# A change to a kernel

A Trainium2 kernel in raw Bass. Each change is traced through the code before it is run; then its result is given, and at the end why.

## The inputs

From the reference program:

~~~python
D_MODEL = 1024
BATCH = 1
SEQ = 256
DEPTH = 2
GRID_W = 64
CTX_LEN = 256
N_MIXERS = 4
Q_BLOCK = 128
ROPE_BASE = 10000.0
EPS = 1e-6
ADA_CHUNKS = 6
RET_HEADS = 4
RET_DK = D_MODEL // RET_HEADS
RET_DV = 2 * RET_DK
RET_CHUNK = 128
DIFF_HEADS = 8
DIFF_DH = D_MODEL // (2 * DIFF_HEADS)
DIFF_DV = 2 * DIFF_DH
NA_HEADS = 16
NA_DH = D_MODEL // NA_HEADS
NA_WIN_H = 8
NA_WIN_W = 16
MLA_HEADS = 16
MLA_Q_RANK = 256
MLA_KV_RANK = 128
MLA_NOPE = 64
MLA_ROPE = 32
MLA_V = 64
MLA_QK = MLA_NOPE + MLA_ROPE
FFN_HIDDEN = -(-8 * D_MODEL // (3 * 256)) * 256
N_MIXERS_2 = 2
D_FF = 4 * D_MODEL
CONV_WIDTH = 31
CONV_DIM = D_MODEL
MLSTM_INNER = 2 * D_MODEL
MLSTM_HEADS = 4
MLSTM_HEAD_DIM = MLSTM_INNER // MLSTM_HEADS
QKV_CONV_WIDTH = 5
CHUNK = 128
N_A = (DEPTH + 1) // 2
N_B = DEPTH // 2
ALPHA = (2 * DEPTH) ** 0.25
BETA = (8 * DEPTH) ** -0.25
LN_EPS = 1e-5
_drawn_inputs = setup_inputs
def setup_inputs(seed=0):
    out = dict(first_inputs(seed))
    for name, value in second_inputs(seed + 1).items():
        if name != "x":
            out[name + "_2"] = value
    return out
def setup_inputs(seed=0):
    import zlib
    import numpy as np
    out = dict(_drawn_inputs(seed))
    spreads = {}
    factors = {'ret_norm_g': 8.0,
     'diff_q_norm_g': 8.0,
     'diff_k_norm_g': 8.0,
     'diff_lambda': 8.0,
     'diff_subln_g': 24.052,
     'ada_b_2': 2.995,
     'conv_b_pw1_2': 8.0,
     'conv_b_dw_2': 8.0,
     'conv_ln_g_2': 35.719,
     'conv_ln_b_2': 41.824,
     'conv_b_pw2_2': 22.635,
     'ml_b_conv_2': 8.0,
     'ml_b_o_2': 26.115,
     'ml_gn_g_2': 28.546,
     'ml_skip_2': 28.586}
    for name, (base, spread) in spreads.items():
        noise = np.random.default_rng([zlib.crc32(name.encode()), seed]).standard_normal(out[name].shape)
        drawn = base * np.exp(spread * noise) if base else spread * noise
        out[name] = __import__('jax').numpy.asarray(drawn.astype(out[name].dtype))
    for name, factor in factors.items():
        out[name] = (out[name] * factor).astype(out[name].dtype)
    return out
~~~

## The kernel

This version passes the check below. Parts that the changes do not touch are left out, as marked.

~~~python
import math
from contextlib import ExitStack
import numpy as np
import concourse.bass as bass
from concourse import mybir
P = 128
D = 1024
LAT = 256
CTX = 256
TOK = LAT + CTX
DC = D // P
GRID_W = 64
# ... lines 13 to 26 left out
ML_INNER, ML_HEADS, ML_DH, ML_TAPS = 2048, 4, 512, 5
# ... lines 28 to 33 left out
EPS, LN_EPS = 1e-6, 1e-5
# ... lines 35 to 65 left out
SLOTS = 4
# ... lines 67 to 79 left out
SHARED = {"conv_w_hi_done": ("decay_exp", RET_HEADS),
# ... lines 81 to 96 left out
          "lat_lo": ("ada_first3", 32),
          "c4_raw": ("d_exp", 32),
          "c4_hi": ("d_score", 32),
          "lat_sum": ("ada_first4", 32),
          "lat_centered": ("ada_first5", 32),
          "x_part": ("ada_first6", 32),
          "ctx_bank": ("ada_first7", 32),
          "g_diag": ("d_max", 32),
          "f1_raw": ("d_max", 33),
          "g_rows": ("d_p", 16),
          "g_copied": ("d_pt", 16),
          "x_turned": ("d_tr", 16),
          "zn_turned": ("d_tr", 17),
          "down_tok": ("d_pv", 16),
# ... lines 111 to 145 left out
def program(nc, weights, ada, c_rows_d, x_t, ctx2_t, vecs_d, consts_d, ret_rope_d, ret_decay_d, diff_tab_d, lam_d,
# ... lines 147 to 152 left out
    MUL, ADD, SUB, MAX, MIN = ALU.mult, ALU.add, ALU.subtract, ALU.max, ALU.min
    ctx = ExitStack()
    with ctx:
        base = (nc.sbuf_base + 31) // 32 * 32
        def at(name, shape, offset, dt=F32):
            return nc.alloc_sbuf_tensor_at(name, shape, dt, offset=base + offset)
        K = 1024
# ... lines 160 to 163 left out
        H_AT, ARENA, TMP_AT, CONST_AT = 64 * K, 96 * K, 192 * K, 202 * K
        HHI = at("h_hi", [P, DC, TOK], H_AT, F32R)
        HLO = at("h_lo", [P, DC, TOK], H_AT + 16 * K, F32R)
        TMP = at("tmp", [P, 2560], TMP_AT)
        IDENT = at("ident", [P, P], CONST_AT)
        ONES = at("ones", [P, P], CONST_AT + 512)
# ... lines 170 to 181 left out
        AREA_B, AREA_E, AREA_F = (ada_area("b", H_AT), ada_area("e", ARENA + 44 * K), ada_area("f", ARENA + 64 * K))
# ... lines 183 to 189 left out
        RET_MASK = at("ret_mask", [P, 2, 512], H_AT)
        RET_EXP = at("ret_exp", [P, 4, 512], H_AT + 4 * K)
        DECAY_D = at("ret_decay", [P, 2, 2, 512], H_AT + 12 * K)
        ATT = at("ret_att", [P, 6, LAT], H_AT + 20 * K)
        ON = at("ret_on", [P, 2, 512], H_AT + 26 * K)
        RSTAT = at("ret_stat", [P, 32], H_AT + 30 * K)
# ... lines 196 to 201 left out
        DQ = at("diff_q", [P, 8, LAT], ARENA)
        DK = at("diff_k", [P, 8, TOK], ARENA + 8 * K)
# ... lines 204 to 219 left out
        DCOL = at("diff_col", [P, 256], ARENA + 88 * K)
# ... lines 221 to 237 left out
        ZD = at("z_down", [P, 2, 2, 512], ARENA + 64 * K)
        LNROWS = at("ln_rows", [P, 4, 1024], ARENA + 72 * K)
        ZTOK = at("z_tok", [P, 2, 2, 512], ARENA + 88 * K)
        GDIAG = at("g_diag", [P, 2 * DC, P], H_AT + 16 * K)
        SPARE = at("h_spare", [P, DC, TOK], H_AT)
        ZCOLS = at("z_cols", [P, 64], H_AT + 31 * K)
# ... lines 244 to 254 left out
        MV = at("ml_v", [P, 4, 2048], H_AT)
        BO = at("ml_b_o", [P, 4096], ARENA + 64 * K)
        MOG = at("ml_o_grp", [P, 2, 2, 1024], ARENA + 80 * K)
        XCL = at("ml_xc_lat", [P, MLC, LAT], ARENA + 64 * K)
        MQ = at("ml_q", [P, MLC, LAT], ARENA + 80 * K)
        XC = at("ml_xc", [P, MLC, TOK], H_AT)
# ... lines 261 to 267 stand in the diff
        R_IN, R_PRE, R_LOG, R_EXP, R_ONE, R_LN, R_SUM, R_SEL = range(8)
        R_DIFF, R_NEG, R_ZERO, R_MAX, R_DIFF_BACK, R_COL_BACK = R_EXP, R_ONE, R_LN, R_IN, R_PRE, R_LOG
        MPTS = [[at("ml_p_f0", [P, 4, LAT], TMP_AT), at("ml_p_b0", [P, 4, LAT], TMP_AT + 4 * K)],
                [at("ml_p_f1", [P, 4, LAT], ARENA + 56 * K), at("ml_p_b1", [P, 4, LAT], ARENA + 60 * K)]]
# ... lines 272 to 276 left out
        M_PAD, M_ACC = TMP[:, 0:ML_IN], TMP[:, 520:520 + ML_OUT]
        COLS_AT = 4 * 512
        M_COLS, M_TRI = TMP[:, COLS_AT:COLS_AT + 48], TMP[:, COLS_AT + 256:COLS_AT + 512]
        M_DEN, M_NEG = TMP[:, COLS_AT + 48:COLS_AT + 52], TMP[:, COLS_AT + 52:COLS_AT + 56]
# ... lines 281 to 286 stand in the diff
        v_spill = nc.dram_tensor("v_spill", (P, 4, 2048), F32).ap()
        c_spill = nc.dram_tensor("c_spill", (P, 4, 1024), F32).ap()
        x_spill = nc.dram_tensor("x_spill", (P, DC, TOK), F32).ap()
        xc_spill = nc.dram_tensor("xc_spill", (P, MLC, LAT), F32).ap()
        o_spill = nc.dram_tensor("o_spill", (P, 2, 4096), F32).ap()
        o_by_head = o_spill.rearrange("p t (d h n) -> p t d h n", d=2, h=ML_HEADS)
        PS = [ctx.enter_context(nc.psum_tensor(f"bank{i}", [P, 512], F32)) for i in range(8)]
        sems = {}
        def S(name):
            held = SHARED[name][0] if name in SHARED else name
            if held not in sems:
                sems[held] = ctx.enter_context(nc.semaphore(held))
            return sems[held]
        def N(name, n):
            return (SHARED[name][1] if name in SHARED else 0) + n
# ... lines 302 to 308 left out
        STREAMS = ((0, slice(0, LAT)), (1, slice(LAT, TOK)))
# ... lines 310 to 342 left out
        DO_TURNS = ((4, (0,)), (5, (1,)), (6, (2, 3)), (7, (4, 5)), (4, (6, 7)))
# ... lines 344 to 438 left out
        def _(pool):
            pool.dma_start(VECS[:, :], vecs_d).then_inc(S("vecs_in"), 16)
            pool.dma_start(ONES[:, :], consts_d[1]).then_inc(S("consts_in"), 16)
# ... lines 442 to 461 left out
            for u in range(16):
                dst = DK[:, u, 0:LAT] if u < 8 else DQ[:, u - 8, :]
                pool.wait_ge(S("dqk_rot"), u + 1)
                own(pool.tensor_tensor(dst, dst, D_COS, MUL))
                pool.wait_ge(S("dqk_sin"), u + 1)
                pool.tensor_tensor(dst, dst, DRT[:, u % 2, :], ADD).then_inc(S("dqk_rope"), 1)
# ... lines 468 to 484 left out
            pool.dma_start(z_spill, MZ[:, :, :]).then_inc(S("z_spilled"), 16)
            pool.wait_ge(S("z_spilled"), 16)
# ... lines 487 to 500 left out
            pool.wait_ge(S("rows_done"), 1)
            pool.dma_start(tmp(4)[:, 256:512], consts_d[2:4].rearrange("a p n -> p a n")).then_inc(S("tri_in"), 16)
            pool.wait_ge(S("rb_copy"), 8)
            for g in range(2):
# ... lines 505 to 513 stand in the diff
            pool.dma_start(MZ2[:, :, :], z_spill).then_inc(S("z_back"), 16)
            for c in range(MLC):
                pool.wait_ge(S("ml_y_hi"), c + 1)
                pool.tensor_tensor(MYLO[:, c, :], tmp(c % 4, LAT), MYHI[:, c, :].bitcast(F32), SUB)\
                    .then_inc(S("ml_y_lo"), 1)
            pool.wait_ge(S("ml_y_raw"), MLC)
# ... lines 520 to 528 left out
        def _(pe):
            mm = nc.tensor.matmul
            def split_mm(out, lhs, rhs, start, stop):
                mm(out, lhs[0], rhs[0], start=start, stop=False)
                mm(out, lhs[0], rhs[1], start=False, stop=False)
                return mm(out, lhs[1], rhs[0], start=False, stop=stop)
# ... lines 535 to 552 left out
            def half_cols(ph, hi, lo, ready, ready_base, bank_left, j, tail, steps):
# ... lines 554 to 568 left out
                def end_chunk(st, c):
                    cols = STREAMS[st][1]
                    for k in range(n - tail, n):
                        last = split_mm(PS[4 * st + c // 2][:, STREAMS[c % 2][1]], w((g0 + k) % SLOTS, c * P, P),
                                        (hi[:, k, cols], lo[:, k, cols]), k == n - tail, k == n - 1)
# ... lines 574 to 585 left out
            def lat_square_sum(i, bank, j):
                pe.wait_ge(S("lat_sq"), N("lat_sq", DC * j + i + 1))
                mm(PS[bank][:, L_COLS], ONES[:, :], hbuf(i)[:, L_COLS], start=i == 0, stop=i == DC - 1)\
                    .then_inc(S("lat_used"), 1)
            def ctx_square_sum(q, i):
                pe.wait_ge(S("sq_done"), q * DC + i + 1)
                mm(PS[3][:, C_COLS], ONES[:, :], hbuf(i)[:, C_COLS], start=i == 0, stop=i == DC - 1)\
                    .then_inc(S("sq_used"), 1)
            def rms_steps(i, q, j):
# ... lines 595 to 598 left out
                elif i == DC - 1:
# ... lines 600 to 604 left out
            def ln_steps(i, j, xbase):
                if i == 1:
                    pe.wait_ge(S("lat_upd"), N("lat_upd", DC * (j + 1)))
                    for c in range(DC):
                        last = mm(PS[0][:, L_COLS], ONES[:, :], X[:, c, L_COLS], start=c == 0, stop=c == DC - 1)
                    last.then_inc(S("lat_sum"), 1)
                elif i >= 3:
                    lat_square_sum(i - 3, 1, j)
                if i == DC - 1:
                    for n in range(DC - 3, DC):
                        lat_square_sum(n, 1, j)
                    for c in range(DC):
                        pe.wait_ge(S("x_upd"), xbase + c + 1)
                        last = mm(PS[3][:, L_COLS], ONES[:, :], X[:, c, C_COLS], start=c == 0, stop=c == DC - 1)
# ... lines 619 to 623 left out
            def gemm_rows(ph, T, m, free, body=8, granted=0, upd0=None, half=None):
# ... lines 625 to 627 left out
                def tile(t, i, s):
                    slot, bank = (g0 + s) % SLOTS, s % 8
# ... lines 630 to 633 left out
                    for k in range(DC):
                        last = split_mm(PS[bank][:, 0:T], w(slot, k * P, P), (HHI[:, k, 0:T], HLO[:, k, 0:T]),
# ... lines 636 to 774 left out
            def dk_spread(h):
# ... lines 776 to 782 left out
                mm(PS[4][:, :], sel, DKLO[:, :], start=False, stop=True).then_inc(S("dk_spread"), 1)
            for t in range(16 + 2):
# ... lines 785 to 801 left out
                if 0 <= u < 16:
                    bank, n, c = (4, 4, u) if u < 8 else (5, 2, u - 8)
# ... lines 804 to 809 left out
                if 0 <= u < 16:
# ... lines 811 to 814 left out
                    mm(PS[6 + u % 2][:, 0:LAT], D_ROT, src, start=True, stop=True).then_inc(S("dqk_rot"), 1)
# ... lines 816 to 835 left out
            for u in range(16 + 3):
                if u < 16:
# ... lines 838 to 840 left out
                    for m in range(2):
                        part = slice(64 * m, 64 * (m + 1))
# ... lines 843 to 863 left out
            def do_turn(i):
                bank, heads = DO_TURNS[i]
# ... lines 866 to 1019 left out
            def up_bank_left(kind, t):
# ... lines 1021 to 1023 left out
                elif u >= MLC:
# ... lines 1025 to 1029 left out
            for n in range(LOOKAHEAD, COUNT["up"]):
# ... lines 1031 to 1033 left out
                if kind == "g":
                    jc, ih = t // 2, t % 2
                    for half in range(2):
                        bank = PS[4 + 2 * ih + half]
                        whi, wlo = w(slot, 512 * half, 512)
                        if jc < MLC - 1:
                            mm(bank[0:32, :], wg(jc, 32), whi, start=jc == 0, stop=False)
                            last = mm(bank[0:16, :], wg(jc, 16), wlo, start=False, stop=False)
                        else:
                            mm(bank[0:16, :], wg(jc, 16), wlo, start=False, stop=False)
                            last = mm(bank[0:32, :], wg(jc, 32), whi, start=False, stop=True)
# ... lines 1045 to 1051 left out
            for grp in range(2):
                def mv_free(b, grp=grp):
                    if grp and b == 0:
                        pe.wait_ge(S("v_done"), 8)
                    elif not grp and b < 4:
                        pe.wait_ge(S("z_free"), MLC - 4 + b + 1)
                    elif not grp and b < 6:
                        pe.wait_ge(S("g_copied_dve"), N("g_copied_dve", b - 3))
                    elif not grp:
# ... lines 1061 to 1064 left out
            for f in range(MLC):
                last = mm(PS[3][:, 32 * f:32 * f + 32], GSUM[0:32, f * P:(f + 1) * P], IDENT[0:32, 0:32],
                          start=True, stop=True)
            last.then_inc(S("g_turned"), 1)
            def gate_part(part, f):
                return X[:, part, LAT + 16 * f:LAT + 16 * f + 16]
            for f in range(MLC + 1):
# ... lines 1072 to 1078 left out
                if f:
                    pe.wait_ge(S("vt_done"), f)
                    last = mm(PS[0][0:16, :], gate_part(2, f - 1), tmp((f - 1) % 2), start=f == 1, stop=f == MLC)
                    last.then_inc(S("gate_mm"), 1)
            for grp in range(4):
                def mo_free(b, grp=grp):
                    if b == 0 and grp == 0:
                        pe.wait_ge(S("gate_acc"), 1)
                    elif b == 0 and grp >= 2:
# ... lines 1088 to 1091 left out
            for c in range(MLC):
                mm(PS[0][0:16, :], gate_part(0, c), XC[:, c, :], start=c == 0, stop=c == MLC - 1)\
# ... lines 1094 to 1096 left out
            for grp in range(2):
# ... lines 1098 to 1109 left out
                for c in range(DC):
                    mm(PS[0][0:16, :], gate_part(1, 8 * grp + c), MK[:, 8 * grp + c, :], start=c == 0, stop=c == DC - 1)\
                        .then_inc(S("gate_mm"), 1)
                pe.wait_ge(S("gate_acc"), 3 + grp)
            for g in range(2):
                mm(PS[6 + g][0:36, :], vec("gate_sel", 36 * g, 36)[0:16, :], tmp(4)[0:16, :], start=True, stop=True)\
# ... lines 1116 to 1134 left out
            def ml_scores(h):
                if h >= 2:
                    pe.wait_ge(S("ml_p"), 4 * (h - 1))
                for j in range(4):
                    for d in range(4):
                        last = mm(PS[2 * (h % 2) + j // 2][:, (j % 2) * LAT:(j % 2 + 1) * LAT],
# ... lines 1141 to 1144 left out
            for d in range(2):
                part = slice(32 * d, 32 * d + 4)
                for j in range(6):
                    if d:
                        row = ROWS[part, R_DIFF_BACK if j < 4 else R_COL_BACK, (j % 4) * P:(j % 4 + 1) * P]
                    else:
                        a = (CTX if j < 2 or j >= 4 else 0) + (j % 2) * P
                        row = ROWS[part, R_DIFF if j < 4 else R_NEG, a:a + P]
                    last = mm(PS[4 + 3 * d][:, (d * 6 + j) * 4:(d * 6 + j) * 4 + 4], row, IDENT[part, part],
# ... lines 1154 to 1156 left out
            for h in range(ML_HEADS):
                for d in range(2):
                    part = slice(32 * d, 32 * d + 4)
                    row = ROWS[part, R_COL_BACK, LAT:2 * LAT] if d else ROWS[part, R_MAX, CTX:TOK]
# ... lines 1161 to 1163 left out
                    mm(PS[5 + n % 2][:, 0:LAT], ROWS[part, R_SEL, h * P:(h + 1) * P], row,
# ... lines 1165 to 1170 left out
            for h in range(ML_HEADS):
# ... lines 1172 to 1174 left out
                if h >= 2:
                    pe.wait_ge(S("ml_h_done"), 4 * (h - 1))
                for n, (d, t, keys) in enumerate(parts):
                    for i, j in enumerate(keys):
                        last = mm(PS[4 + h % 2][:, n:n + 1], MPT(h, d)[:, j, t * P:(t + 1) * P], ONES[:, 0:1],
                                  start=i == 0, stop=i == len(keys) - 1)
                last.then_inc(S("ml_den"), 1)
                for n, (d, t, keys) in enumerate(parts):
                    m = 4 * h + n
                    if m >= 2:
                        pe.wait_ge(S("ml_h_done"), m - 1)
                    for i, j in enumerate(keys):
                        last = mm(PS[6 + n % 2][:, :], MPT(h, d)[:, j, t * P:(t + 1) * P],
                                  MV2[:, j, 512 * h:512 * (h + 1)], start=i == 0, stop=i == len(keys) - 1)
# ... lines 1189 to 1201 stand in the diff
                last.then_inc(S("hn_tr"), 1)
# ... lines 1203 to 1211 stand in the diff
                pe.wait_ge(S("w_lo_done"), g0 + s + 1)
                pe.wait_ge(S("ml_y_lo"), 2 * s + 2)
                for t in range(2):
                    if s == 0:
# ... lines 1216 to 1238 left out
        def _(act):
            def f(out, in_, func, **kw):
                return nc.scalar.activation(out, in_, func, **kw)
# ... lines 1242 to 1254 left out
            def std(q, T, bank, ln=0):
                act.wait_ge(S("sq_used"), DC * (q + 1))
                f(tmp(2, T), PS[bank][:, 0:T], ACT.Sqrt, scale=1.0 / D, bias=vec("eps", ln)).then_inc(S("std_done"), 1)
            def squares(q, T, z, ready, ready_base, bank=0):
# ... lines 1259 to 1263 left out
                f(CELL[:, 1:2], ONES[:, 0:1], ACT.Sqrt)
                std(q, T, bank, 1 if bank else 0)
            def h_hi(m, T, shift):
                for c in range(DC):
                    act.wait_ge(S("raw_done"), m * DC + c + 1)
                    for st, cols in STREAMS[:T // LAT]:
                        last = f(HHI[:, c, cols], hbuf(c)[:, cols], ACT.Identity, bias=shift(c, st))
# ... lines 1271 to 1281 left out
            def lat_root(bank, j, ln):
                act.wait_ge(S("lat_used"), N("lat_used", DC * (j + 1)))
                f(tmp(2)[:, L_COLS], PS[bank][:, L_COLS], ACT.Sqrt, scale=1.0 / D, bias=vec("eps", ln))\
                    .then_inc(S("lat_std"), 1)
            def ctx_root(q, ln):
                act.wait_ge(S("sq_used"), DC * (q + 1))
                f(tmp(2)[:, C_COLS], PS[3][:, C_COLS], ACT.Sqrt, scale=1.0 / D, bias=vec("eps", ln))\
                    .then_inc(S("std_done"), 1)
            def lat_h_hi(c, j, shift):
                act.wait_ge(S("lat_raw"), N("lat_raw", DC * j + c + 1))
                f(HHI[:, c, L_COLS], hbuf(c)[:, L_COLS], ACT.Identity, bias=shift(c, 0)).then_inc(S("lat_hi"), 1)
            def ctx_h_hi(m, shift):
                for c in range(DC):
                    act.wait_ge(S("raw_done"), m * DC + c + 1)
                    f(HHI[:, c, C_COLS], hbuf(c)[:, C_COLS], ACT.Identity, bias=shift(c, 1)).then_inc(S("h_hi_done"), 1)
            def rms_halves(q, m, j, x0, shift):
# ... lines 1298 to 1301 left out
                f(CELL[:, 1:2], ONES[:, 0:1], ACT.Sqrt)
# ... lines 1303 to 1315 left out
            def ln_halves(ph, q, m, j, ln, shift):
                for c in range(DC):
                    lat_square(c, c, j, "lat_centered", DC * (j - 2) + c + 1)
                f(CELL[:, 1:2], ONES[:, 0:1], ACT.Sqrt)
# ... lines 1320 to 1333 left out
            def log_sigmoid(q, a, e, u, l, weights=None):
# ... lines 1335 to 1337 left out
                f(e, a, ACT.Exp, scale=-1.0).then_inc(S("ls_exp"), 1)
# ... lines 1339 to 1383 left out
            for h in range(RET_HEADS):
# ... lines 1385 to 1388 left out
                for t in range(4):
                    n = 4 * h + t
                    st = 16 * (t % 2)
                    act.wait_ge(S("ret_var"), n + 1)
                    f(RSTAT[:, st + 9:st + 10], RSTAT[:, st + 8:st + 9], ACT.Sqrt).then_inc(S("ret_std"), 1)
                    act.wait_ge(S("ret_nmr"), n + 1)
                    if n >= 2:
                        act.wait_ge(S("on_t_done"), n - 1)
                    f(ON[:, t % 2, :], PS[3 + t][:, :], ACT.Identity, scale=RSTAT[:, st + 10:st + 11],
                      bias=RSTAT[:, st + 11:st + 12]).then_inc(S("on_done"), 1)
# ... lines 1399 to 1407 left out
            def ffn(layer, T, q, m, x0):
# ... lines 1409 to 1430 left out
                for t in range(FFN_C):
                    hi_ahead("ffn1_out", t, t)
                    c = t - CTX2_AT
                    if 0 <= c < DC:
                        act.wait_ge(S("c4_raw"), N("c4_raw", c + 1))
                        f(HHI[:, c, C_COLS], hbuf(c)[:, C_COLS], ACT.Identity, bias=shift(c, 1)).then_inc(S("c4_hi"), 1)
            ffn(0, TOK, 1, 1, 0)
            rms_halves(2, 2, 1, 8, shifts(1, 0))
            for t in range(16):
# ... lines 1440 to 1445 left out
                dst = DK[:, t, :] if t < 8 else DQ[:, t - 8, :]
                f(dst, PS[t % 4][:, 0:T], ACT.Copy, scale=vec("diff_k_g" if t < 8 else "diff_q_g"))\
                    .then_inc(S("dqk_raw"), 1)
                if t == 8:
                    act.wait_ge(S("dqk_var"), 1)
                    f(D_KR, D_KR, ACT.Sqrt).then_inc(S("dqk_std"), 1)
# ... lines 1452 to 1455 left out
            f(D_QR, D_QR, ACT.Sqrt).then_inc(S("dqk_std"), 1)
# ... lines 1457 to 1463 left out
            for u in range(16 + 4):
                if u < 16:
                    for m in range(2):
# ... lines 1467 to 1471 left out
                        f(DE[:, u % 2, m, :], PS[2 * (u % 2) + m][:, :], ACT.Exp, scale=D_QR[:, q:q + 1],
                          bias=DCOL[:, col:col + 1], accum_out=(D_S0, D_S1)[m][:, u:u + 1]).then_inc(S("d_exp"), 1)
# ... lines 1474 to 1488 left out
            f(D_VAR, D_VAR, ACT.Sqrt).then_inc(S("d_std"), 1)
            for i, (bank, heads) in enumerate(DO_TURNS):
                act.wait_ge(S("d_turned"), N("d_turned", i + 1))
                n = len(heads)
                f(DOHI[:, heads[0]:heads[0] + n, :].rearrange("p h n -> p (h n)"), PS[bank][:, 0:n * LAT], ACT.Copy,
                  scale=DCOL[:, 1:2]).then_inc(S("do_hi_done"), 1)
# ... lines 1495 to 1498 left out
            def conv_diag(p):
                if p >= 2:
                    act.wait_ge(S("conv_pe_done"), p - 1)
                for j in range(PE_TAPS[p]):
                    tap = p * CONV_W + CONV_W - PE_TAPS[p] + j
                    f(CDHI[:, p % 2, j, :], IDENT[:, :], ACT.Copy, scale=vec("w_dw", tap))
                    last = f(CDLO[:, p % 2, j, :], IDENT[:, :], ACT.Copy, scale=WDLO[:, tap:tap + 1])
                last.then_inc(S("conv_diag_done"), 1)
            act.wait_ge(S("conv_w_lo_done"), N("conv_w_lo_done", 1))
            for t in range(16):
# ... lines 1509 to 1512 left out
                if t % 2 == 0:
# ... lines 1514 to 1516 left out
                    f(tmp(3 + p % 2), PS[3 * (p % 2)][:, :], ACT.Sigmoid, bias=vec("b_pw1", 8 + p))\
# ... lines 1518 to 1526 left out
            for c in range(DC):
# ... lines 1528 to 1530 left out
                own(f(tmp(c % 2), CZ[:, c, :], ACT.Silu, scale=vec("conv_ln_g", c), bias=vec("conv_ln_b", c)))
                f(HHI[:, c, :], tmp(c % 2), ACT.Copy).then_inc(S("cz_hi_done"), 1)
            weights_only("pw2", 1)
            def mlp(j, T, q, m, ln):
# ... lines 1535 to 1537 left out
                for n, (ph, ph_out, done) in enumerate(MLP_PARTS[j]):
# ... lines 1539 to 1555 left out
                f(CELL[:, 1:2], ONES[:, 0:1], ACT.Sqrt)
                for t in range(2):
                    act.wait_ge(S("tok_var"), N("tok_var", t + 1))
                    f(ZCOL[:, t, 2:3], ZCOL[:, t, 1:2], ACT.Sqrt, bias=vec("eps", 1)).then_inc(S("tok_std"), 1)
            mlp(0, TOK, 5, 5, 1)
            for n in range(COUNT["up"]):
# ... lines 1562 to 1572 left out
                elif kind == "z":
# ... lines 1574 to 1590 left out
            def x_conv(k):
                act.wait_ge(S("mconv_done"), k + 1)
                f(XC[:, k, 0:LAT], M_ACC[:, 0:LAT], ACT.Silu, bias=vec("ml_b_conv", k))
                f(XC[:, k, LAT:TOK], M_ACC[:, ML_CTX:ML_CTX + CTX], ACT.Silu, bias=vec("ml_b_conv", k))\
# ... lines 1595 to 1647 left out
            for h in range(1, ML_HEADS):
                for d in range(2):
                    ml_exps(h, d)
            act.wait_ge(S("ml_scores_done"), ML_HEADS)
            for g in range(2):
                for c in range(DC):
# ... lines 1654 to 1674 stand in the diff
            for t in range(COUNT["down"] - 2):
                hi_ahead("down", t, t)
                if t < 5:
                    y_hi(6 + 2 * t)
                    y_hi(7 + 2 * t)
            def down_root(t):
                act.wait_ge(S("down_var"), N("down_var", t + 1))
                f(ZCOL[:, t, 2:3], ZCOL[:, t, 1:2], ACT.Sqrt, bias=vec("eps", 1)).then_inc(S("down_std"), 1)
            def down_normed(t):
                act.wait_ge(S("down_nmr"), N("down_nmr", t + 1))
                f(ZD[:, t, 1, :], ZD[:, t, 1, :], ACT.Identity, scale=ZCOL[:, t, 3:4], bias=ZCOL[:, t, 0:1])\
# ... lines 1686 to 1690 left out
            def first_features(g):
                act.wait_ge(S("zn_turned"), N("zn_turned", g // 2 + 1))
                for c in (2 * g, 2 * g + 1):
                    f(FRAW[0][:, c, :], turned(0, c), ACT.Identity, scale=fused_gain(c), bias=fused_shift(c, 0))
                    last = f(HHI[:, c, 0:P], turned(0, c), ACT.Identity, scale=fused_gain(c), bias=fused_shift(c, 0))
# ... lines 1696 to 1711 left out
        def _(dve):
# ... lines 1713 to 1757 left out
            def inverse_std(q, T):
                dve.wait_ge(S("std_done"), q + 1)
                own(V.reciprocal(tmp(2, T), tmp(2, T)))
            def modulate(m, T, scale, shift, normed=True):
                for c in range(DC + 1):
                    if c < DC:
                        if c >= 4:
                            dve.wait_ge(S("h_lo_done"), m * DC + c - 3)
                        for st, cols in streams(T):
                            if normed:
                                last = V.scalar_tensor_tensor(hbuf(c)[:, cols], X[:, c, cols], scale(c, st),
                                                              tmp(2)[:, cols], MUL, MUL)
                            else:
                                last = V.tensor_scalar(hbuf(c)[:, cols], X[:, c, cols], scale(c, st), None, MUL)
                        last.then_inc(S("raw_done"), 1)
                    g = c - 1
                    if g >= 0:
                        dve.wait_ge(S("h_hi_done"), m * DC + g + 1)
                        for st, cols in streams(T):
                            last = V.scalar_tensor_tensor(HLO[:, g, cols], hbuf(g)[:, cols], shift(g, st),
                                                          HHI[:, g, cols].bitcast(F32), ADD, SUB)
# ... lines 1779 to 1781 left out
            def residual(ph, T, layer, gate, x0):
                for o in range(DC):
                    bank_ready(dve, ph, o)
                    for st, cols in streams(T):
                        last = V.scalar_tensor_tensor(X[:, o, cols], PS[o][:, cols], mod(layer, gate, o, st),
                                                      X[:, o, cols], MUL, ADD)
                    last.then_inc(S("x_upd"), 1)
                dve.wait_ge(S("x_upd"), x0 + DC)
            def part_residual(ph, layer, gate, tail):
                for o in range(DC):
# ... lines 1792 to 1795 left out
                    for st, cols in STREAMS:
                        last = V.scalar_tensor_tensor(X[:, o, cols], PS[o][:, cols], mod(layer, gate, o, st),
                                                      X[:, o, cols], MUL, ADD)
                    last.then_inc(S("x_part"), 1)
            def half_residual(c, st, layer, gate):
                cols = STREAMS[st][1]
                return V.scalar_tensor_tensor(X[:, c, cols], PS[4 * st + c // 2][:, STREAMS[c % 2][1]],
                                              mod(layer, gate, c, st), X[:, c, cols], MUL, ADD)
# ... lines 1804 to 1812 left out
            def lat_inverse(j):
                dve.wait_ge(S("lat_std"), N("lat_std", j + 1))
                own(V.reciprocal(tmp(2)[:, L_COLS], tmp(2)[:, L_COLS]))
            def ctx_inverse(q):
                dve.wait_ge(S("std_done"), q + 1)
                own(V.reciprocal(tmp(2)[:, C_COLS], tmp(2)[:, C_COLS]))
            def lat_raw(c, j, scale):
                if c >= 4:
                    dve.wait_ge(S("lat_lo"), N("lat_lo", DC * j + c - 3))
                V.scalar_tensor_tensor(hbuf(c)[:, L_COLS], X[:, c, L_COLS], scale(c, 0), tmp(2)[:, L_COLS], MUL, MUL)\
# ... lines 1823 to 1827 left out
            def ctx_modulate(m, scale, shift):
                for c in range(DC + 1):
                    if c < DC:
                        if c >= 4:
                            dve.wait_ge(S("h_lo_done"), m * DC + c - 3)
                        V.scalar_tensor_tensor(hbuf(c)[:, C_COLS], X[:, c, C_COLS], scale(c, 1), tmp(2)[:, C_COLS],
# ... lines 1834 to 1991 left out
            def ret_stats(h, t):
# ... lines 1993 to 1998 left out
                V.tensor_scalar(RSTAT[:, st + 8:st + 9], RSTAT[:, st + 7:st + 8], EPS, None, ADD)\
                    .then_inc(S("ret_var"), 1)
                dve.wait_ge(S("ret_std"), n + 1)
                own(V.reciprocal(RSTAT[:, st + 10:st + 11], RSTAT[:, st + 9:st + 10]))
                V.scalar_tensor_tensor(RSTAT[:, st + 11:st + 12], RSTAT[:, st + 6:st + 7], -1.0,
                                       RSTAT[:, st + 10:st + 11], MUL, MUL).then_inc(S("ret_nmr"), 1)
# ... lines 2005 to 2036 left out
            def ffn(layer, T, q, m, x0):
# ... lines 2038 to 2068 left out
                else:
                    tiles(dve, COUNT[ph], 8, tile)
                    rows_back(5)
                    scale, shift = mods(2, 0)
# ... lines 2073 to 2091 left out
                    for c in range(DC):
# ... lines 2093 to 2100 left out
                        V.tensor_scalar(hbuf(c)[:, L_COLS], X[:, c, L_COLS], scale(c, 0), None, MUL).then_inc(S("raw_done"), 1)
# ... lines 2102 to 2108 left out
            for t in range(16 + 2):
# ... lines 2110 to 2131 left out
                if t == 9:
                    dve.wait_ge(S("dqk_std"), 1)
                    V.reciprocal(D_KR, D_KR).then_inc(S("dk_rstd"), 1)
# ... lines 2135 to 2194 left out
            def do_lo(i):
                bank, heads = DO_TURNS[i]
                n = len(heads)
                part = slice(heads[0], heads[0] + n)
# ... lines 2199 to 2274 left out
            def norm_gains(g, b, j, layer, first):
                a = layer * 2 * ADA_TILES
                sc, sh = (MOD[:, a + 2 * DC * k:a + 2 * DC * (k + 1)] for k in (first + 1, first))
                gain, bias = vec(g, 8 * j, DC), vec(b, 8 * j, DC)
# ... lines 2279 to 2302 left out
            def tok_var(t):
                V.bn_aggr(ZCOL[:, t, 0:2], ZSTAT[:, t, :]).then_inc(S("tok_var"), 1)
# ... lines 2305 to 2326 left out
            def mlp_residual(t, half):
                z, cols = ZD[:, t, half, :], slice(512 * half, 512 * half + 512)
                own(V.scalar_tensor_tensor(z, z, ALPHA, LNROWS[:, 0, cols], MUL, MUL))
                own(V.scalar_tensor_tensor(z, LNROWS[:, 1, cols], ALPHA, z, MUL, ADD))
            def down_norm(t):
                tok_sum(ZD, 0, t, 1, turned(t, 1))
                tok_stats(ZD, t, 1)
                V.bn_aggr(ZCOL[:, t, 0:2], ZSTAT[:, t, :]).then_inc(S("down_var"), 1)
# ... lines 2335 to 2341 left out
            def down_features():
                for g in range(2):
                    part = slice(4 * g, 4 * g + 4)
                    dve.wait_ge(S("f0_hi"), N("f0_hi", 2 * g + 2))
                    V.tensor_tensor(HLO[:, part, 0:P], FRAW[0][:, part, :], HHI[:, part, 0:P].bitcast(F32), SUB)
                for g in range(5):
# ... lines 2348 to 2354 left out
                    if g:
                        part = slice(2 * g - 2, 2 * g)
# ... lines 2357 to 2435 left out
            for n in range(COUNT["up"]):
# ... lines 2437 to 2449 left out
                elif kind == "z" and t >= DC:
# ... lines 2451 to 2477 left out
            def conv_chunk(k):
                for dst, cols in ((2, slice(0, LAT)), (ML_CTX + 2, slice(LAT, TOK))):
                    last = V.tensor_tensor(M_PAD[:, dst:dst + LAT], XMHI[:, k, cols].bitcast(F32),
                                           XMLO[:, k, cols].bitcast(F32), ADD)
# ... lines 2482 to 2484 left out
                for j in range(ML_TAPS):
# ... lines 2486 to 2488 left out
                    elif j < ML_TAPS - 1:
# ... lines 2490 to 2535 left out
            for g, dst in ((0, R(R_IN)), (1, R(R_PRE))):
                V.tensor_copy(dst[:, 0:CTX], PS[6 + g][0:36, LAT:TOK])
                own(V.tensor_copy(dst[:, CTX:TOK], PS[6 + g][0:36, 0:LAT]))
                last = V.tensor_copy(dst[BACK, :], PS[6 + g][BACK, ::-1])
# ... lines 2540 to 2567 left out
            def ml_args(h):
                if h >= 2:
                    dve.wait_ge(S("ml_num"), 4 * (h - 1))
# ... lines 2571 to 2589 left out
            def ml_out(h):
                den = PS[4 + h % 2][:, 0:4]
                exp_m = M_COLS.rearrange("p (d j h) -> p d j h", d=2, j=6)[:, :, 4:6, h]
                dve.wait_ge(S("ml_den"), h + 1)
                own(V.tensor_scalar(M_NEG, den, -1.0, None, MUL))
                own(V.tensor_tensor(M_DEN, den, M_NEG, MAX))
                own(V.tensor_tensor(M_DEN.rearrange("p (d t) -> p d t", d=2), M_DEN.rearrange("p (d t) -> p d t", d=2),
# ... lines 2597 to 2622 stand in the diff
            ml_args(1)
            dve.wait_ge(S("exp_m_done"), 1)
            for h in range(ML_HEADS):
                ml_probs(h)
                if h:
# ... lines 2628 to 2642 stand in the diff
                y = tmp(c % 4, LAT)
                if c >= 4:
                    dve.wait_ge(S("ml_y_lo"), c - 3)
                dve.wait_ge(S("hn_tr"), c + 1)
                V.scalar_tensor_tensor(y, PS[4 + c % 4][:, 0:LAT], vec("gn_g", c), XCL[:, c, :], MUL, ADD)\
# ... lines 2648 to 2654 stand in the diff
                if t < 5:
                    y_chunk(6 + 2 * t)
                    y_chunk(7 + 2 * t)
                if t == 5:
# ... lines 2659 to 2678 left out
def _constants():
# ... lines 2680 to 2687 left out
    for par, ang in enumerate(_rope_angles(RET_DK // 4)):
# ... lines 2689 to 2704 left out
    sel = np.zeros((36, ML_HEADS * P), f32)
    for d in range(2):
        sel[32 * d:32 * d + ML_HEADS] = np.repeat(np.eye(ML_HEADS, dtype=f32), P, axis=1)
# ... lines 2708 to 2724 left out
def kernel(**inputs):
# ... lines 2726 to 2760 left out
    for h in range(ML_HEADS):
# ... lines 2762 to 2765 left out
    named = {
# ... lines 2767 to 2788 left out
        "eps": np.broadcast_to(np.array([[EPS, LN_EPS]], f32), (P, 2)),
# ... lines 2790 to 2810 left out
~~~

## The check

Each version is built for the chip and then run in the instruction-level simulator with its race detector on. The run must end, and the outputs must be finite and agree with the reference within bounds. A version can fail by a data race, a semaphore race, a deadlock, NaN or inf, wrong values, a read of memory that it has not written, or a refusal by the build. The simulator fills memory that was never written with NaN and refuses most reads of bytes that still belong to an earlier tile. The race detector takes semaphore waits and drains, with what follows from them, as order. Queue order serves between TensorE's matmuls and transposes, except in the row-tile case below; on another engine it does not order a compute instruction's write after an earlier compute instruction's read, whatever the distance. It also counts as data races, when nothing orders them, two engines on one PSUM bank and 32-partition quadrant, reads included; two matmuls from different row tiles of one tiling mode into one bank and quadrant; and two Pool instructions in which different Q7 cores both read or both write the same 16 partitions, the cores being counted from each operand's start partition. A wait on an engine's compute instruction covers its earlier compute instructions. Most reads of SBUF or PSUM bytes last written under another tensor's name are refused, padding included.

## Change 1, to the kernel above

~~~diff
--- before.py
+++ after.py
@@ -261,7 +261,9 @@
         MK = at("ml_k", [P, MLC, TOK], H_AT)
         MV2 = at("ml_v2", [P, 4, 2048], ARENA)
         MH = at("ml_h", [P, 2, 2048], ARENA + 32 * K)
-        MO2 = at("ml_o2", [P, 2, 2, 512], ARENA + 48 * K)
+        MO2S = [at("ml_o2", [P, 2, 2, 512], ARENA + 48 * K), at("ml_o2_third", [P, 2, 2, 512], H_AT)]
+        def MO2(h):
+            return MO2S[h == 2]
         ROWS = at("ml_rows", [36, 8, 512], ARENA + 64 * K)
         XR = at("x_split", [P, DC, TOK], 48 * K, F32R)
         GSUM = at("ml_g_sum", [32, 2048], ARENA + 80 * K)
@@ -281,6 +283,8 @@
         GN_STATS, GN_AGGR = TMP[:, COLS_AT + 64:COLS_AT + 112], TMP[:, COLS_AT + 112:COLS_AT + 128]
         GN_VAR, GN_RSTD = TMP[:, COLS_AT + 128:COLS_AT + 136], TMP[:, COLS_AT + 136:COLS_AT + 144]
         GN_NMR = TMP[:, COLS_AT + 144:COLS_AT + 152]
+        def gn_part(cols, heads):
+            return cols.rearrange("p (t h) -> p t h", t=2)[:, :, heads[0]:heads[-1] + 1]
         LG = TMP[:, COLS_AT + 40:COLS_AT + 48]
         LS_RET = [TMP[:, COLS_AT + 8 * i:COLS_AT + 8 * i + 8] for i in range(5)]
         z_spill = nc.dram_tensor("z_spill", (P, MLC, LAT), F32).ap()
@@ -505,9 +509,11 @@
                 pool.wait_ge(S(f"o_spilled{g}"), 32)
             pool.wait_ge(S("ml_cols_copy"), 1)
             for h in range(ML_HEADS):
-                if h:
-                    pool.wait_ge(S("head_done"), 2 * h)
-                pool.dma_start(MO2[:, :, :, :], o_by_head[:, :, :, h, :])\
+                if h == 1:
+                    pool.wait_ge(S("head_done"), 2)
+                elif h == 3:
+                    pool.wait_ge(S("head_done"), 4)
+                pool.dma_start(MO2(h)[:, :, :, :], o_by_head[:, :, :, h, :])\
                     .then_inc(S("o_back"), 16)
             pool.dma_start(XCL[:, :, :], xc_spill).then_inc(S("xcl_back"), 16)
             pool.wait_ge(S("ml_scores_done"), ML_HEADS)
@@ -1189,13 +1195,12 @@
                     last.then_inc(S("ml_num"), 1)
                 if h + 2 < ML_HEADS:
                     ml_scores(h + 2)
-            pe.wait_ge(S("g_diag"), N("g_diag", 1))
-            for n, bank in enumerate((0, 2, 1, 3)):
-                mm(PS[bank][:, :], ONES[:, :], GDIAG[:, 4 * n:4 * n + 4, :].rearrange("p c n -> p (c n)"),
-                   start=True, stop=True).then_inc(S("g_rows"), 1)
             def turn_h(f):
+                pe.wait_ge(S("hn_done"), 6 if f < 12 else 8)
                 if f >= 4:
                     pe.wait_ge(S("ml_y_done"), f - 3)
+                elif f >= 2:
+                    pe.wait_ge(S("ml_h_done"), 13 + f)
                 for t in range(2):
                     last = nc.tensor.transpose(PS[4 + f % 4][:, t * P:(t + 1) * P], MH[:, t, f * P:(f + 1) * P],
                                                IDENT[:, :])
@@ -1203,9 +1208,14 @@
             g0, n_half = FIRST["down"], MLC // 2
             def down_block(half, s, t):
                 return tok_block("down", MYHI, MYLO, half, s, t, s == n_half - 1)
-            pe.wait_ge(S("hn_done"), 8)
-            for f in range(4):
+            for f in range(3):
                 turn_h(f)
+            pe.wait_ge(S("g_diag"), N("g_diag", 1))
+            for n, bank in enumerate((0, 2, 1, 3)):
+                mm(PS[bank][:, :], ONES[:, :], GDIAG[:, 4 * n:4 * n + 4, :].rearrange("p c n -> p (c n)"),
+                   start=True, stop=True).then_inc(S("g_rows"), 1)
+                if n == 1:
+                    turn_h(3)
             for s in range(n_half):
                 for f in range(4 + 2 * s, min(6 + 2 * s, MLC)):
                     turn_h(f)
@@ -1654,21 +1664,31 @@
                     last = f(GDIAG[:, DC * g + c, :], IDENT[:, :], ACT.Copy, scale=mod(3, (2, 5)[g], c, 0))
             last.then_inc(S("g_diag"), 1)
             f(CELL[:, 1:2], ONES[:, 0:1], ACT.Sqrt)
-            act.wait_ge(S("ret_var"), 17)
-            f(GN_VAR, GN_VAR, ACT.Sqrt).then_inc(S("ret_std"), 1)
-            act.wait_ge(S("ret_nmr"), 17)
-            for h in range(ML_HEADS):
-                z = MH[:, 0, 512 * h:512 * (h + 1)]
-                f(z, z, ACT.Identity, scale=GN_RSTD[:, h:h + 1], bias=GN_NMR[:, h:h + 1]).then_inc(S("hn_done"), 1)
+            def gn_root(q, heads):
+                act.wait_ge(S("ret_var"), 17 + q)
+                var = gn_part(GN_VAR, heads)
+                f(var, var, ACT.Sqrt).then_inc(S("ret_std"), 1)
+            def gn_normed(q, heads):
+                act.wait_ge(S("ret_nmr"), 17 + q)
+                for h in heads:
+                    z = MH[:, 0, 512 * h:512 * (h + 1)]
+                    f(z, z, ACT.Identity, scale=GN_RSTD[:, h:h + 1], bias=GN_NMR[:, h:h + 1]).then_inc(S("hn_done"), 1)
+            gn_root(0, range(3))
+            gn_normed(0, range(3))
             def copy_gate_row(n):
                 act.wait_ge(S("g_rows"), N("g_rows", n + 1))
                 f(gate_row(n // 2, n % 2), halves(PS[(0, 2, 1, 3)[n]][:, :]), ACT.Copy).then_inc(S("g_copied"), 1)
             def y_hi(c):
                 act.wait_ge(S("ml_y_raw"), c + 1)
                 f(MYHI[:, c, :], tmp(c % 4, LAT), ACT.Copy).then_inc(S("ml_y_hi"), 1)
+            y_hi(0)
+            y_hi(1)
             for n in range(2):
                 copy_gate_row(n)
-            for c in range(6):
+            gn_root(1, range(3, 4))
+            y_hi(2)
+            gn_normed(1, range(3, 4))
+            for c in range(3, 6):
                 y_hi(c)
             for n in range(2, 4):
                 copy_gate_row(n)
@@ -2597,26 +2617,41 @@
                                     exp_m, MAX))
                 own(V.reciprocal(M_DEN, M_DEN))
                 dve.wait_ge(S("o_back"), 16 * (h + 1))
-                for d in range(2):
-                    for t in range(2):
-                        n = 2 * d + t
-                        dst = MH[:, t, 512 * h:512 * (h + 1)] if d == 0 else MO2[:, t, 1, :]
-                        dve.wait_ge(S("ml_num"), 4 * h + n + 1)
-                        V.scalar_tensor_tensor(dst, PS[6 + n % 2][:, :], M_DEN[:, n:n + 1], MO2[:, t, d, :], MUL, MUL)\
-                            .then_inc(S("ml_h_done"), 1)
+                def part(n):
+                    d, t = n // 2, n % 2
+                    dst = MH[:, t, 512 * h:512 * (h + 1)] if d == 0 else MO2(h)[:, t, 1, :]
+                    dve.wait_ge(S("ml_num"), 4 * h + n + 1)
+                    V.scalar_tensor_tensor(dst, PS[6 + n % 2][:, :], M_DEN[:, n:n + 1], MO2(h)[:, t, d, :], MUL, MUL)\
+                        .then_inc(S("ml_h_done"), 1)
+                for n in range(3):
+                    part(n)
+                dve.wait_ge(S("ml_h_done"), 4 * h + 3)
+                ml_head_stats(h, 0)
+                part(3)
+                if h + 1 < ML_HEADS:
+                    ml_last_stats(h)
+            def ml_head_stats(h, t):
+                r, hs = t * ML_HEADS + h, MH[:, t, 512 * h:512 * (h + 1)]
+                V.tensor_tensor(hs, hs, MO2(h)[:, t, 1, :], ADD).then_inc(S("head_done"), 1)
+                dve.wait_ge(S("head_done"), 2 * h + t + 1)
+                own(V.bn_stats(GN_STATS[:, 6 * r:6 * r + 6], hs))
+                own(V.bn_aggr(GN_AGGR[:, 2 * r:2 * r + 2], GN_STATS[:, 6 * r:6 * r + 6]))
+            def ml_last_stats(h):
                 dve.wait_ge(S("ml_h_done"), 4 * h + 4)
-                for t in range(2):
-                    hs = MH[:, t, 512 * h:512 * (h + 1)]
-                    V.tensor_tensor(hs, hs, MO2[:, t, 1, :], ADD).then_inc(S("head_done"), 1)
-                for t in range(2):
-                    r = t * ML_HEADS + h
-                    dve.wait_ge(S("head_done"), 2 * h + t + 1)
-                    last = V.bn_stats(GN_STATS[:, 6 * r:6 * r + 6], MH[:, t, 512 * h:512 * (h + 1)])
-                own(last)
-                for t in range(2):
-                    r = t * ML_HEADS + h
-                    last = V.bn_aggr(GN_AGGR[:, 2 * r:2 * r + 2], GN_STATS[:, 6 * r:6 * r + 6])
-                own(last)
+                ml_head_stats(h, 1)
+            def gn_var(heads):
+                V.tensor_scalar(gn_part(GN_VAR, heads), gn_part(GN_AGGR[:, 1:16:2], heads), LN_EPS, None, ADD)\
+                    .then_inc(S("ret_var"), 1)
+            def gn_rstd(q, heads):
+                dve.wait_ge(S("ret_std"), 17 + q)
+                own(V.reciprocal(gn_part(GN_RSTD, heads), gn_part(GN_VAR, heads)))
+                V.scalar_tensor_tensor(gn_part(GN_NMR, heads), gn_part(GN_AGGR[:, 0:16:2], heads), -1.0,
+                                       gn_part(GN_RSTD, heads), MUL, MUL).then_inc(S("ret_nmr"), 1)
+            def gn_normed(q, heads):
+                dve.wait_ge(S("ret_nmr"), 17 + q)
+                for h in heads:
+                    z, r = MH[:, 1, 512 * h:512 * (h + 1)], ML_HEADS + h
+                    V.tensor_scalar(z, z, GN_RSTD[:, r:r + 1], GN_NMR[:, r:r + 1], MUL, ADD).then_inc(S("hn_done"), 1)
             ml_args(0)
             dve.wait_ge(S("tri_in"), 16)
             dve.wait_ge(S("rb_copy"), 8)
@@ -2628,15 +2663,10 @@
                     ml_out(h - 1)
                     if h + 1 < ML_HEADS:
                         ml_args(h + 1)
+            gn_var(range(3))
+            gn_rstd(0, range(3))
+            gn_normed(0, range(3))
             ml_out(ML_HEADS - 1)
-            V.tensor_scalar(GN_VAR, GN_AGGR[:, 1:16:2], LN_EPS, None, ADD).then_inc(S("ret_var"), 1)
-            dve.wait_ge(S("ret_std"), 17)
-            own(V.reciprocal(GN_RSTD, GN_VAR))
-            V.scalar_tensor_tensor(GN_NMR, GN_AGGR[:, 0:16:2], -1.0, GN_RSTD, MUL, MUL).then_inc(S("ret_nmr"), 1)
-            dve.wait_ge(S("ret_nmr"), 17)
-            for h in range(ML_HEADS):
-                z, r = MH[:, 1, 512 * h:512 * (h + 1)], ML_HEADS + h
-                V.tensor_scalar(z, z, GN_RSTD[:, r:r + 1], GN_NMR[:, r:r + 1], MUL, ADD).then_inc(S("hn_done"), 1)
             dve.wait_ge(S("z_back"), 16)
             dve.wait_ge(S("xcl_back"), N("xcl_back", 16))
             def y_chunk(c):
@@ -2648,7 +2678,14 @@
                     .then_inc(S("ml_y_done"), 1)
                 dve.wait_ge(S("ml_y_done"), c + 1)
                 V.tensor_tensor(y, y, MZ2[:, c, :], MUL).then_inc(S("ml_y_raw"), 1)
-            for c in range(6):
+            y_chunk(0)
+            y_chunk(1)
+            ml_last_stats(ML_HEADS - 1)
+            gn_var(range(3, 4))
+            y_chunk(2)
+            gn_rstd(1, range(3, 4))
+            gn_normed(1, range(3, 4))
+            for c in range(3, 6):
                 y_chunk(c)
             for t in range(COUNT["down"] - 2):
                 lo_ahead("down", t, t)
~~~

### Trace

1. The hunks, in the diff's order.
 - Layout: `MO2` becomes `MO2(h)`. Heads 0, 1 and 3 use `ml_o2` (ARENA+48K); head 2 uses the new `ml_o2_third` (H_AT, 2·2·512·4 = 8 KiB).
 - `gn_part`: a `[P,2,len]` view of the 8-column and strided norm statistics.
 - Pool: `o_back` DMAs for heads 0..3; `head_done` waits only before heads 1 (2) and 3 (4).
 - PE: `turn_h` gains `hn_done` and `ml_h_done` waits; the GDIAG matmuls (banks 0, 2, 1, 3) move behind `turn_h(0..2)`.
 - ACT: norm split into heads 0-2 and head 3; `y_hi` and `copy_gate_row` reordered.
 - DVE: `ml_out` split into `part`, `ml_head_stats`, `ml_last_stats`; norm in two rounds; `y_chunk(0..2)` interleaved.

2. Does `ml_o2_third` land on live bytes? `MK` is `[P, MLC, TOK]` at H_AT, 2 KiB a chunk, so the new tensor covers chunks 0..3. With 16 chunks and 4 heads, these belong to head 0. The head 2 DMA is issued after Pool passes `pool.wait_ge(S("head_done"), 2)`, so head 0's numerators are finished, and those matmuls stand behind its scores on PE. `GDIAG` starts at H_AT+16K, beyond the 8 KiB. The `MZ2` definition is left out, so its overlap is not judged. The DMA writes the bytes under the new name before `MO2(h)[:, t, d, :]` reads them. No fault in the printed lines.

3. Is `ml_o2` overwritten early? Head 1's DMA waits `head_done` ≥ 2: both additions of head 0 are over. Head 3's waits 4: both additions of head 1 are over, and these are the last readers of `MO2(1)`. The buffer reuse is ordered.

4. Does the earlier `XCL` load hurt? Pool formerly passed `head_done` 6 before it; now 4. `XCL` (ARENA+64K, 16 KiB) covers `ROWS`. The printed PE reads of `ROWS` (column turns and `R_SEL` spreads) precede the first `ml_den` in program order, and `head_done` 4 follows head 1's numerators. Closed.

5. The semaphore of these DMAs, with values:
 - h=0: issued at once, +16. DVE `dve.wait_ge(S("o_back"), 16 * (h + 1))` waits 16; only this DMA is issued by then, because head 1's needs `head_done` 2.
 - h=1: issued after `head_done` 2, +16.
 - h=2: the branches are `if h == 1` and `elif h == 3`, so there is no wait. It is issued directly after h=1, +16 on the same `o_back`.
 - DVE for head 1 waits `o_back` ≥ 32.

 Question: can 32 be reached before head 1's DMA has landed? The old code waited `head_done` 2·h before every later DMA, and that needed the previous load's consumer; one load was in flight. Now two are. From 16, the count may take, say, 10 from h=1 and 6 from h=2 and reach 32 with head 1's block incomplete. The Trainium skill's page on DMA says that two DMAs in flight sharing one semaphore can satisfy a wait before the earlier one has landed, and that DMAs on one engine or queue are not ordered in completion. No other wait stands between `o_back` and `part(0)`, which reads `MO2(1)`. So the wait at 32 can be met by different increments.

6. Does the same hold for head 2 and head 3? Head 3's DMA waits `head_done` 4, which follows DVE's pass at 32 only. Nothing on Pool waits for 48. Head 2's load may still be in flight when head 3's starts, so DVE's wait at 48 is also ambiguous. Head 3's wait at 64 needs all 64 increments and is sound. The finding is a semaphore race at 32, and again at 48.

7. PSUM reuse under the early `turn_h`:
 - f=0, bank 4: last holds head 2's denominators, read in `ml_out(2)` before DVE's `gn_normed(0, range(3))`; `hn_done` ≥ 6 covers it.
 - f=1, bank 5: holds head 3's denominators. PE has passed `pe.wait_ge(S("ml_h_done"), m - 1)` with m=15, hence 14, and `part(0)` and `part(1)` stand after the denominator reads, closed by the `own` reciprocal.
 - f=2, bank 6: waits 13+2 = 15, meaning `part(2)` is done.
 - f=3, bank 7: waits 16, meaning `part(3)` is done.
 - f=4 on: `ml_y_done` f−3 covers the previous holder.

 Banks are ordered.

8. Can `hn_done` 6 be met too soon? Heads 0-2 give three from ACT and three from DVE. Head 3's increments need `ret_nmr` 18, which DVE gives after `y_chunk(2)`, itself behind `hn_tr` 3 and so behind `turn_h(2)`'s wait for 6. The six are exact. Chunks f<12 belong to heads 0-2, and f≥12 wait for 8.

9. Deadlock. DVE does `gn_var` (17), ACT roots (17), DVE continues without PE, then `ml_out(3)` releases PE's last numerators through `ml_h_done` 13 and 14. PE then turns f=0..2; `y_chunk(0)` and `y_chunk(1)` serve `y_hi(0)` and `y_hi(1)`. ACT takes gate rows 0 and 1, which PE issues after `turn_h(2)` with no need of head 3's norm. ACT `gn_root(1)` has `ret_var` 18 from DVE, `y_hi(2)` has `y_chunk(2)`, and DVE's `ret_std` 18 arrives before that `y_hi`. `turn_h(3)` needs 16, given by `part(3)`. No cycle.

10. Same-engine hazards on DVE. `M_DEN` is rewritten by the next `ml_out`; for h<3, `ml_last_stats(h)` waits `ml_h_done` 4h+4 after all parts. `ml_head_stats(h, 0)` needs parts 0 and 2, covered by `ml_h_done` 4h+3. The addition is followed by a `head_done` wait, then `own` statistics. Closed.

11. `gn_part` operands: GN_AGGR's odd columns give index 2(4t+h)+1, which matches `r = t * ML_HEADS + h`; views `[P,2,3]` and `[P,2,1]` are ordinary free-dimension patterns. Head 3's columns are 3 and 7, disjoint from the first round. The values agree. `gate_row` and `MYHI` placements are left out and not judged.

12. Weighing: banks, norm rounds and ordering of the engines close. The fault is `o_back`: the unguarded head 2 DMA shares a semaphore with head 1's while DVE waits for the intermediate count 32. This holds in the code on every schedule, because nothing orders the two completions. It also exposes `MO2(1)` to a stale read, but the ambiguous wait is the root and is met first. The forecast is a semaphore race.

Verdict before the run: it fails with a semaphore race (chance of passing: 13 in 100).

### Result

The version failed with a semaphore race.

~~~text
SemaphoreRace: DVE (I-26523) waits for semaphore $157 o_back >= 32, which can be met by Pool (I-2265) (incremented it to 32) and also by Pool (I-2266) (incremented it to 48): on hardware the wait may pass after either.
~~~

## Trying a fix

Steps 5 and 6 found it: Pool's I-2265 (head 1) and I-2266 (head 2) both feed `o_back >= 32`; 48 repeats it. Pool must see each load land before issuing the next. `MZ2`, likely over `ml_o2_third`, also lost its `head_done` 6 bound; that returns.

~~~diff
--- before.py
+++ after.py
@@ -514,8 +514,11 @@
                 elif h == 3:
                     pool.wait_ge(S("head_done"), 4)
+                if h >= 2:
+                    pool.wait_ge(S("o_back"), 16 * h)
                 pool.dma_start(MO2(h)[:, :, :, :], o_by_head[:, :, :, h, :])\
                     .then_inc(S("o_back"), 16)
             pool.dma_start(XCL[:, :, :], xc_spill).then_inc(S("xcl_back"), 16)
             pool.wait_ge(S("ml_scores_done"), ML_HEADS)
+            pool.wait_ge(S("head_done"), 6)
             pool.dma_start(MZ2[:, :, :], z_spill).then_inc(S("z_back"), 16)
             for c in range(MLC):
~~~

Pool's waits at 32 and 48 put every later `o_back` increment after the counted ones, so all DVE waits become exact. Head 2 still loads without head 1's consumer. Neither new wait closes a cycle: loads land unaided, and `head_done` 6 needs only loads already issued. The remaining risk is a hidden overlap of `ml_o2_third` or `MYHI` in left-out lines, or a bank hazard in the new norm order; passing is likelier than not. Chance of passing: 80 in 100.

The patched version passed the check.

The run confirms that the `o_back` race is gone; the patched version was not run on a chip. "Pool must see each load land before issuing the next" overstates it: a separate semaphore for head 2 would serve. The patch gives up the overlap of the loads of heads 1 and 2, and that of heads 2 and 3. The `MZ2` overlap is a guess at left-out lines; no run tested the added `head_done` 6 wait alone, so it may be needless order.

## Why change 1 failed

A wait for an intermediate count of DMA increments is sound only if each increment that it does not count is ordered after the wait or after the counted increments. The Trainium skill's DMA page gives the hardware ground: the engine increments of a later DMA on the same semaphore can fill the count. Before the change, `pool.wait_ge(S("head_done"), 2 * h)` held each later load until DVE had consumed the previous one. On a chip, head 1's `part` could read `MO2(1)` before its data has landed. Not run.

The trace in hindsight. Step 5 decided it, and the run confirmed it. Step 6's further ambiguity at 48 follows from the same code: Pool waits only for `head_done` 4 before head 3's load, which does not show that head 2's has landed. The patched version orders that too, with Pool's wait for 48. Two statements in steps 2 and 3 were too strong, since both need the waits at 32 and 48 to be exact. Step 2 says that head 2's DMA writes `ml_o2_third` before it is read, but the wait at 48 may pass before that load has landed. Step 3 calls the reuse of `ml_o2` ordered, but `head_done` 4 shows that head 1's load has landed only if the wait at 32 does. Step 2 left the placement of `MZ2` open and step 11 those of `gate_row` and `MYHI`. The failing run does not settle them. The patched version passed with the printed layout, but with a `head_done` 6 wait before the `MZ2` load, so it does not show whether `MZ2` overlaps `ml_o2_third`.

To carry over. When a change drops a wait so that a second DMA can be issued before the first is consumed, check whether both increment one semaphore and some wait asks for the intermediate count. The Trainium skill's DMA page calls for one semaphore per in-flight slot; a wait for the first load's full count before the second is issued also closes it, at the price of their overlap.
